# A change to a kernel

A Trainium2 kernel in raw Bass. Each change is traced through the code before it is run; then its result is given, and at the end why.

## The inputs

From the reference program:

~~~python
D_MODEL = 1024
BATCH = 1
SEQ = 256
DEPTH = 2
HEAD_DIM = 64
N_SB = 6
N_DSA = 6
N_IDX = 8
IDX_DIM = 64
TOPK_MAX = 256
N_HG = 4
HG_DK = 128
HG_DV = 64
D_FF = 4 * D_MODEL
ROPE_THETA = 500000.0
ROT_DIM = HEAD_DIM // 4
Q_BLOCK = 128
HG_CHUNK = 64
EPS = 1e-6
F_MIN = 1e-12
NEG = -1e30
W_SB = N_SB * HEAD_DIM
W_DSA = N_DSA * HEAD_DIM
W_HF = N_HG * HG_DK
W_HV = N_HG * HG_DV
IDX_SCALE = (IDX_DIM * N_IDX) ** -0.5
SPLITS = (W_SB, W_SB, W_SB,
          W_DSA, HEAD_DIM, HEAD_DIM,
          N_IDX * IDX_DIM, IDX_DIM, N_IDX,
          W_HF, W_HF, W_HV, W_HV,
          D_MODEL, D_MODEL, D_MODEL)
D_IN = sum(SPLITS)
DEPTH_2 = 1
MEM_LEN = 256
GRID_W = 64
NA_HEADS = D_MODEL // (2 * HEAD_DIM)
NA_WIN_ROWS = 8
NA_WIN_COLS = 16
DIL_PAIRS = ((128, 1), (512, 4), (2048, 16))
DIL_GROUPS = len(DIL_PAIRS)
DIL_HEADS_PER_GROUP = D_MODEL // (4 * HEAD_DIM)
DIL_HEADS = DIL_GROUPS * DIL_HEADS_PER_GROUP
DIL_BLOCK = 128
MEM_HEADS = 4
T5_BUCKETS = 32
T5_MAX_DIST = 1024
def setup_inputs(seed=0):
    out = dict(first_inputs(seed))
    for name, value in second_inputs(seed + 1).items():
        if name != "x":
            out[name + "_2"] = value
    return out
def setup_inputs(seed=0):
    import zlib
    import numpy as np
    out = dict(_drawn_inputs(seed))
    spreads = {}
    factors = {'norm_mix': 3.234,
     'qn_dsa': 5.829,
     'kn_dsa': 6.961,
     'hgrn_lb': 3.562,
     'hgrn_onorm': 4.469,
     'g_mix_2': 8.0,
     'qk_gain_2': 4.251,
     't5_table_2': 4.041,
     'g_mem_2': 8.0,
     'b_r1_2': 64.0,
     'b_r2_2': 34.768,
     'na_rpb_2': 4.558,
     'g_ffn_2': 8.0}
    for name, (base, spread) in spreads.items():
        noise = np.random.default_rng([zlib.crc32(name.encode()), seed]).standard_normal(out[name].shape)
        drawn = base * np.exp(spread * noise) if base else spread * noise
        out[name] = jnp.asarray(drawn.astype(out[name].dtype))
    for name, factor in factors.items():
        out[name] = (out[name] * factor).astype(out[name].dtype)
    return out
~~~

## The kernel

This version passes the check below. Parts that the changes do not touch are left out, as marked.

~~~python
import math
from contextlib import ExitStack
import numpy as np
import concourse.bass as bass
from concourse import mybir
F32 = mybir.dt.float32
U32 = mybir.dt.uint32
ALU = mybir.AluOpType
ACT = mybir.ActivationFunctionType
AX = mybir.AxisListType
P = 128
T = 256
NT = T // P
D = 1024
KD = D // P
DEPTH = 2
HD = 64
# ... lines 18 to 32 left out
RH = 18
# ... lines 34 to 45 left out
MSLOTS = 12
# ... lines 47 to 58 left out
FM = {n: (n, w - 1) for n, _, w in PROJ[-4:]}
# ... lines 60 to 81 left out
def block2_steps():
# ... lines 83 to 102 left out
    for u in range(6, 19):
        four = unit(u)
# ... lines 105 to 110 left out
ADDS = {"m1": ((0, 0, 1), (1, 1, 1)), "m4": ((0, 0, 1), (1, 0, 1)), "m5": ((0, 0, -1), (0, 1, 1)),
        "m2": ((1, 0, 1), (1, 1, -1)), "m7": ((0, 0, 1),), "m3": ((0, 1, 1), (1, 1, 1)), "m6": ((1, 1, 1),)}
DOWN_THERE = (("m7", "m2"), ("m3", "m6"))
UP_ORDER = ("m1", "m5", "m4", "m2", "m6", "m3", "m7")
UP_PLACE = {"m2": ("ux", 0), "m6": ("ux", 1), "m3": ("ux", 2), "m7": ("ux", 3),
            "m1": ("uy", 0), "m5": ("uy", 1), "m4": ("uy", 2)}
# ... lines 117 to 122 stand in the diff
    gates = iter([("g", m) for m in range(24 - LATE_GATES)])
    def g(n=1):
# ... lines 125 to 155 left out
class Banks:
# ... lines 157 to 160 left out
        self.at = {}
    def give(self, key, long=False, told=True):
        if long:
            b = RING + self.long_turn % 2
            self.long_turn += 1
        else:
            b = self.turn % self.ring
            self.turn += 1
        self.give_at(key, b, told)
    def give_at(self, key, b, told=True):
        assert key not in self.at, key
        self.at[key] = (b, self.uses[b], self.fulls[b] if told else None)
        self.uses[b] += 1
        self.fulls[b] += told
    def bank(self, key):
        return self.at[key][0]
    def full(self, key):
        b, _, f = self.at[key]
        return self.full_sem[b], f + 1
    def freed(self, key):
        b, u, _ = self.at[key]
        return self.free_sem[b], u + 1
# ... lines 183 to 185 left out
def build(nc, a, out):
    ctx = ExitStack()
    with ctx:
        ctx.enter_context(nc.allow_non_contiguous_dma(reason="parameter columns of a few KiB"))
        def sb(name, shape, dt=F32):
            return ctx.enter_context(nc.sbuf_tensor(name, shape, dt))
        def sem(name):
            return ctx.enter_context(nc.semaphore(name))
        CW = a["c_main"].shape[1]
# ... lines 195 to 198 left out
        hT = sb("hT", [P, KD, T])
        small = sb("small", [P, 512])
        REGION = 27584
        region = sb("region", [P, REGION + CW])
        cst = region[:, REGION:REGION + CW]
        class Cutter:
            def __init__(self, tile, end, at=0):
                self.tile, self.end, self.at = tile, end, at
            def cut(self, *dims):
                n = math.prod(dims)
                v = self.tile[:, self.at:self.at + n]
                self.at += n
                assert self.at <= self.end, self.at
                if len(dims) == 2:
                    v = v.rearrange("p (a b) -> p a b", a=dims[0])
                elif len(dims) == 3:
                    v = v.rearrange("p (a b c) -> p a b c", a=dims[0], b=dims[1])
                return v
# ... lines 217 to 241 left out
        ss, sd, rs = s_(7, NT), s_(7, NT), s_(7, NT)
# ... lines 243 to 255 left out
        A = Cutter(region, REGION)
        sqT, skT, sv = A.cut(3, T), A.cut(3, T), A.cut(NT, 384)
        dv = A.cut(NT, HD)
        at_RT = A.at
# ... lines 260 to 262 left out
        R = A.cut(NT, RH, HD)
        mixT = Cutter(region, REGION, at_R).cut(KD, T)
        E = [Cutter(region, REGION, at_R + 1024 * j).cut(N_HG, T) for j in range(2)]
# ... lines 266 to 271 left out
        hv, hgs = A.cut(NT, T), A.cut(NT, T)
        at_sbA = A.at + 768
        sbL = A.cut(N_SB, 384)
        at_rel = A.at
        rel = [A.cut(T) for _ in range(2)]
        score, negsel = A.cut(NT, T), A.cut(NT, T)
# ... lines 278 to 283 stand in the diff
        A.at += 768
        gT = A.cut(24, T)
        hR = gT[:, 0:8, :]
        at_hq = at_f - 1024
        mem_rows = Cutter(region, REGION, at_hq).cut(NT, D)
        memT = Cutter(region, REGION, at_f + 1024).cut(KD, T)
# ... lines 290 to 304 left out
        M.at = REGION - 4096
# ... lines 306 to 328 left out
        def prb2(u):
            if u % 3 == 0:
                return (own_flat if u < DIL_UNITS else hT_flat)[:, 0:1536]
# ... lines 332 to 337 stand in the diff
        t5_onehot, t5_tab = gT_flat[0:32, 2048:3584], gT_flat[0:32, 5120:5132]
        t5_rows = gT_flat[0:4, 3584:5120]
        def oT2(c):
# ... lines 341 to 372 left out
        psum = [ctx.enter_context(nc.psum_tensor(f"bank{b}", [P, 512], F32)) for b in range(8)]
# ... lines 374 to 379 left out
        bank_full = [sem(f"bank{b}_full") for b in range(8)]
        bank_free = [sem(f"bank{b}_free") for b in range(8)]
        slot_full = [sem(f"slot{j}_full") for j in range(MSLOTS)]
        (x_late_loaded, first_half_loaded, down_chunk_used, consts_loaded, x_loaded, first_loaded, eps_set, act_step, dve_step, ss_ready, ffn_squared, ffn_summed,
         rs_ready, diag_ready, log1p_ready, exp_z_ready, sp_ready, sba_ready, head_sums, head_std, R_ready, sig_ready, f_ready,
         logf_ready, level_exponents, level_exps, level_ready, o_sums, o_std, og_ready, rel_used, rowmax_ready,
         exps_ready, probs_ready, probsT_used, gates_ready, mix_ready, hid_ready, lb_shifted, lb_exps,
# ... lines 387 to 393 stand in the diff
             "logf_ready level_exponents level_exps level_ready o_sums o_std og_ready rel_used rowmax_ready "
             "exps_ready probs_ready probsT_used gates_ready mix_ready hid_ready lb_shifted lb_exps "
             "mem_loaded kv_stored kv_loaded dense_turned dense_hT t5_loaded t5_masked t5_stored t5_copied bias_loaded seg_squared seg_sums seg_std seg_normed "
# ... lines 397 to 403 stand in the diff
        NCH = len(chunks)
        chunk_at = {c[0]: n for n, c in enumerate(chunks)}
        arrive, slot_total = [], [0] * MSLOTS
        for n, c in enumerate(chunks):
            slot_total[n % SLOTS] += 16 * {"w_br": 3, "w_down": 2}.get(c[2], 1)
            arrive.append((slot_full[n % SLOTS], slot_total[n % SLOTS]))
# ... lines 410 to 414 left out
        def slot(n):
            return ring[:, n % SLOTS, :, :]
        bk = Banks(bank_full, bank_free)
        last_use = [None] * NCH
        def used(chunk, key):
            last_use[chunk_at[chunk]] = bk.full(key)
# ... lines 421 to 425 left out
        for l in range(DEPTH):
# ... lines 427 to 429 left out
            give_turns(l, "hT", 1)
            bk.give((l, "d", 1))
            used((l, "d"), (l, "d", 1))
            for n, _, w in projections(l)[1:-4]:
                if n == "hi":
                    bk.give((l, "rsb"))
# ... lines 436 to 444 stand in the diff
                    if s in FM.values():
                        used((l, s[0]), (l,) + s)
                elif s[0] == "g":
                    bk.give((l,) + s, long=s[1] in BESIDE_HEADS)
                    if s[1] % 4 == 3:
                        used((l, ("g", s[1] // 4)), (l,) + s)
# ... lines 451 to 620 left out
        N_MIX, N_MEM, N_MLP, N_P, N_FFN = (0, 3), 1, (2, 4), 5, 6
        ACT_TURNS = {n: (0, 1) if n in (N_MIX[1], N_P) else (0, 2) for n in range(N_FFN)}
# ... lines 623 to 627 left out
        def gate_weights(l, c):
            w = slot(chunk_at[(l, seven_chunk(c))])
            return [[w[:, 4 * kh:4 * kh + 4, 256 * fh:256 * fh + 256] for kh in range(2)] for fh in range(2)]
        def gate_sums(l, c):
            own_, a21 = own_quarters, gate_weights(l, c)[1][0]
# ... lines 633 to 638 stand in the diff
            v = slot(chunk_at[(l, ("down", c4))]).rearrange("p (h t n) f -> p h t n f", h=2, t=2)
            return [[v[:, h, :, n, :] for n in range(2)] for h in range(2)]
# ... lines 641 to 672 left out
        def load_expert_chunks(queue):
            for m in range(QUADS * QCH):
                if m >= MSLOTS:
                    queue.wait_ge(*exp_last[m - MSLOTS])
                elif EXP_SLOT[m] in (8, 9):
                    queue.wait_ge(*bk.freed((2, "dl", DIL_UNITS - 1, 1, 1)))
# ... lines 679 to 681 left out
                elif EXP_SLOT[m] in (6, 7):
                    queue.wait_ge(*bk.freed((2, "dl", NA_UNITS - 1, 0, 1)))
                elif EXP_SLOT[m] == HALVES:
                    queue.wait_ge(ffn_squared, 2 * NT)
                    queue.wait_ge(*bk.freed((2, "router", NT - 1)))
                elif EXP_SLOT[m] < SLOTS:
                    queue.wait_ge(*last_use[NCH - SLOTS + (EXP_SLOT[m] - NCH) % SLOTS])
                else:
                    queue.wait_ge(*bk.freed((2, "pair", KD - 1)))
# ... lines 691 to 693 left out
        def _(sp):
# ... lines 695 to 698 left out
            sp.dma_start(slot(0)[:, 0:4, :], first[:, 0:4, :]).then_inc(first_half_loaded, 16)
            sp.dma_start(x[:, :, 512:1024], rows[:, :, 512:1024]).then_inc(x_late_loaded, 16)
            sp.dma_start(slot(0)[:, 4:8, :], first[:, 4:8, :]).then_inc(arrive[0][0], 16)
            for n, (_, l, name, r0, kt, c0, w) in enumerate(chunks):
# ... lines 703 to 711 left out
                if name == "w_br":
                    k = 0
                    for part, kk in (("w_br_sb", 3), ("w_br_dsa", 3), ("w_br_hgrn", 2)):
                        src = a[part][l, :, c0:c0 + w].rearrange("(k p) n -> p k n", p=P)
                        sp.dma_start(s[:, k:k + kk, 0:w], src).then_inc(arrive[n][0], 16)
                        k += kk
                elif name == "w_down":
                    for h in range(2):
                        rows = slice(D_FF // 2 * h + r0, D_FF // 2 * h + r0 + 2 * P)
                        sp.dma_start(s[:, 4 * h:4 * h + 4, :].rearrange("p (t n) f -> p t (n f)", t=2),
                                     a[name][l, rows, :].rearrange("(t p) n -> p t n", p=P)).then_inc(arrive[n][0], 16)
                else:
                    src = a[name][l, r0:r0 + kt * P, c0:c0 + w].rearrange("(k p) n -> p k n", p=P)
                    sp.dma_start(s[:, 0:kt, 0:w], src).then_inc(arrive[n][0], 16)
# ... lines 726 to 738 left out
            for r in range(4):
                i, n = r % 2, r // 2
                sp.wait_ge(*bk.freed((2, "y", 2 * i + n)))
# ... lines 742 to 781 left out
        def _(pe):
            mm, turn = nc.tensor.matmul, nc.tensor.transpose
            def bank_of(key):
                if bk.at[key][1]:
                    pe.wait_ge(*bk.before(key))
                return psum[bk.bank(key)]
            def full(ins, key):
                ins.then_inc(bank_full[bk.bank(key)], 1)
            def arrived(chunk):
                n = chunk_at[chunk]
                pe.wait_ge(*arrive[n])
                return slot(n)
            def wait_freed(keys):
                last = {}
                for k in keys:
                    s, v = bk.freed(k)
                    last[bk.bank(k)] = max(v, last.get(bk.bank(k), 0))
                for b in sorted(last):
                    pe.wait_ge(bank_free[b], last[b])
# ... lines 801 to 827 left out
            def first_rows(n, keys, w, act):
# ... lines 829 to 835 left out
                if n == 0:
                    pe.wait_ge(*arrive[0])
# ... lines 838 to 843 left out
            def attention(at, kind, u):
# ... lines 845 to 867 left out
                elif kind == "dp":
# ... lines 869 to 872 left out
                    for g, (_, _, v) in enumerate(segs):
                        for kt in range(NT):
                            n = NT * g + kt
                            for hh in range(2):
                                c = 2 * T * g + T * hh + P * kt
# ... lines 878 to 883 stand in the diff
                s1, s2, s3, s4 = gate_sums(l, c)
                r1, r2, r3, r4 = [gate_rows_sums[c not in FM][:, j] for j in range(4)]
                left, right = {"m1": (a11, b11), "m2": (a12, b21), "m3": (s4, b22), "m4": (a22, r4),
                               "m5": (s1, r1), "m6": (s2, r2), "m7": (s3, r3)}[m]
                if t2 == 0:
# ... lines 889 to 894 left out
                    if m in GATE_ORDER[2:6]:
                        pe.wait_ge(quarter_sums_ready, 12 * l + 4 * SEVENS.index(c) + GATE_ORDER.index(m) - 1)
                if m in GATE_STARTS:
                    bank_of((l, GATE_STARTS[m], c, t2))
                name, place = UP_PLACE[m]
# ... lines 900 to 905 left out
            for l in range(DEPTH):
# ... lines 907 to 909 left out
                for name, cols, _ in projections(l)[1:7 if l == 0 else 6]:
# ... lines 911 to 917 left out
                    if name == "kv":
                        turn_half(N_MEM, 0)
# ... lines 920 to 925 stand in the diff
                                    raw_tile if name != "kv" else lambda k: memT[:, k, :], i)
                wait_freed([(l, "rsb")])
                for s in MIX:
# ... lines 929 to 1000 left out
                    elif kind == "hl":
# ... lines 1002 to 1005 left out
                        for h in range(2):
                            for i in range(NT):
                                hh, lo, c = 2 * hp + h, i * P, P * (2 * h + i)
                                left = (E[j % 2] if j < 8 else kT)[:, hh, lo:lo + P]
                                right = (E[j % 2] if j < 8 else hqT)[:, hh, lo:lo + P]
# ... lines 1011 to 1017 stand in the diff
                            o0, o1 = b[:, HD * h:HD * h + HD], b[:, T + HD * h:T + HD * h + HD]
                            mm(o0, attT[:, h, 0, :], v0, start=True, stop=True)
# ... lines 1020 to 1057 left out
                def up_product(c, t2, m):
                    (a11, a12), (a21, a22) = up_weights(l, c)
                    s = [up_sums[c % 2][:, j] for j in range(4)]
                    left, right = {"m1": (a11, b11), "m2": (a12, b21), "m3": (s[3], b22), "m4": (a22, h_sums[:, 3]),
                                   "m5": (s[0], h_sums[:, 0]), "m6": (s[1], h_sums[:, 1]), "m7": (s[2], h_sums[:, 2])}[m]
                    name, place = UP_PLACE[m]
# ... lines 1064 to 1073 left out
                pe.wait_ge(up_sums_ready, 8 * l + 1)
                pe.wait_ge(h_sums_ready, 4 * l + 1)
# ... lines 1076 to 1082 left out
                pe.wait_ge(h_sums_ready, 4 * l + 4)
# ... lines 1084 to 1086 left out
                for c in range(1, 8):
                    arrived((l, ("up", c)))
                    pe.wait_ge(up_sums_ready, 8 * l + c + 1)
# ... lines 1090 to 1094 left out
                for c4 in range(8):
                    arrived((l, ("down", c4)))
                    pe.wait_ge(*hid_done(l, 17 + 2 * c4))
                    pe.wait_ge(sums_ready, 8 * l + c4 + 1)
# ... lines 1099 to 1208 left out
            def expert_chunk(m):
# ... lines 1210 to 1213 left out
                four = wslot[j].rearrange("p k n -> p (k n)").rearrange("p (e f) -> p e f", e=4)
# ... lines 1215 to 1319 left out
        def _(act):
            A_ = nc.scalar.activation
            steps = [0]
            def link(ins):
                ins.then_inc(act_step, 1)
                steps[0] += 1
                act.wait_ge(act_step, steps[0])
            def read(key):
                act.wait_ge(*bk.full(key))
                return psum[bk.bank(key)]
            def free(ins, key):
                ins.then_inc(bank_free[bk.bank(key)], 1)
            def norm(n):
# ... lines 1333 to 1346 left out
                else:
                    link(t)
                    A_(sd[:, n, :], ss[:, n, :], ACT.Sqrt, bias=eps_c, scale=1.0 / D).then_inc(ss_ready, 1)
            def seg_square(j):
                buf, col, nh, g, sc, c = segments[j]
                w = nh * HD
                for i in range(NT):
                    keys = [(0, "kv", i)] if j == 0 else \
                        [(2, "p", cc, i) for cc in range(col // 512, (col + w - 1) // 512 + 1)]
                    for k in keys:
                        act.wait_ge(*bk.freed(k))
# ... lines 1358 to 1362 left out
            def seg_sqrt(j):
                nh = segments[j][2]
                act.wait_ge(seg_sums, j + 1)
                A_(seg_sd[:, :, 0:nh], seg_ss[:, :, 0:nh], ACT.Sqrt, bias=eps_c, scale=1.0 / HD).then_inc(seg_std, 1)
            def attention(at, kind, u):
                segs, i, _ = at.duos[u]
                U, w = at.first + u, T * len(at.duos[u][0])
                if kind == "dl":
                    if len(at.parts(u)) > 1:
                        act.wait_ge(rowmax_ready, at.in_parts(u))
                    for hh in range(2):
                        if len(at.parts(u)) == 1:
                            act.wait_ge(*bk.freed((at.tag, "dl", u, 0, hh)))
# ... lines 1376 to 1379 left out
                elif kind == "dt":
                    if U >= 2:
                        act.wait_ge(probsT_used, U - 1)
                    for g in range(len(segs)):
                        key = (at.tag, "dt", u, g)
                        free(A_(at.prT[U % 2][:, 2 * T * g:2 * T * g + 2 * T], read(key)[:, :], ACT.Copy), key)
                elif kind == "dp" and u % 2 == 1:
# ... lines 1387 to 1392 stand in the diff
                act.wait_ge(rs_ready, N_MIX[l] + 1)
                r_ = [rs[:, N_MIX[l], i:i + 1] for i in range(NT)]
                for i in range(NT):
# ... lines 1396 to 1405 stand in the diff
                    A_(R[:, i, 17, :], b[:, 0:HD], ACT.Copy, scale=r_[i])
                    free(A_(iw[:, i, :], b[:, HD:HD + N_IDX], ACT.Copy, scale=rs_idx[:, l, i:i + 1]), (l, "ik", i))
                if l == 0:
                    norm(N_MEM)
                    act.wait_ge(rs_ready, N_MEM + 1)
                    for i in range(NT):
                        free(A_(mem_kv[:, i, :], read((0, "kv", i))[:, :], ACT.Copy, scale=rs[:, N_MEM, i:i + 1]),
# ... lines 1413 to 1422 stand in the diff
                    act.wait_ge(lb_shifted, 1)
                    A_(lb_e, lb_e, ACT.Exp).then_inc(lb_exps, 1)
                    seg_square(0)
                    seg_sqrt(0)
                for s in MIX:
# ... lines 1428 to 1432 left out
                    elif kind == "gc":
                        A_(gate_corners[s[2]][:, 6, :], read((l, "gy") + s[1:])[:, 0:P], ACT.Copy).then_inc(seven_m1_copied, 1)
                    elif kind == "gf":
                        c, t2 = s[1:]
                        act.wait_ge(*bk.freed((l, "gy", c, t2)))
# ... lines 1438 to 1441 left out
                    elif kind == "gs":
                        n = 24 - LATE_GATES
                        for m in range(n):
                            act.wait_ge(*bk.freed((l, "g", m)))
# ... lines 1446 to 1458 stand in the diff
                            t = A_(sbL[:, h, :], read((l, "z", h))[:, 0:384], ACT.Abs)
                        link(t)
                        two = sbL[:, 2 * s[1]:2 * s[1] + 2, :]
                        A_(two, two, ACT.Exp, scale=-1.0).then_inc(exp_z_ready, 1)
# ... lines 1463 to 1469 left out
                    elif kind == "u":
                        two = sbL[:, 2 * s[1]:2 * s[1] + 2, :]
                        for h in (2 * s[1], 2 * s[1] + 1):
                            act.wait_ge(*bk.freed((l, "u", h)))
# ... lines 1474 to 1489 left out
                    elif kind == "on":
                        act.wait_ge(o_sums, l + 1)
                        A_(sd8, ss8, ACT.Sqrt, bias=eps_c, scale=1.0 / HD).then_inc(o_std, 1)
# ... lines 1493 to 1498 left out
                for n in range(16):
                    c, t2 = n // 2, n % 2
                    A_(corners[t2][:, 6, :], read((l, "uy", c, t2))[:, 0:P], ACT.Copy).then_inc(m1_copied, 1)
                    act.wait_ge(*bk.freed((l, "uy", c, t2)))
                    four = corners[t2][:, 0:4, :]
                    link(A_(four, four, ACT.Relu))
                    A_(tiles[:, c, t2], four.rearrange("p (f i) t -> p f (i t)", f=2), ACT.Square).then_inc(hid_ready, 1)
# ... lines 1506 to 1542 left out
            A_(sd[:, N_FFN, :], ss[:, N_FFN, :], ACT.Sqrt, bias=eps_c, scale=1.0 / D).then_inc(ss_ready, 1)
            act.wait_ge(rs_ready, N_FFN + 1)
            act.wait_ge(*bk.full((2, "h2T", 3)))
            for i in range(NT):
                A_(x[:, i, :], x[:, i, :], ACT.Copy, scale=rs[:, N_FFN, i:i + 1]).then_inc(h_rows_ready, 1)
# ... lines 1548 to 1550 left out
            for q in range(QUADS):
                A_(quad_hid, read((2, "up", q, 0))[:, :], ACT.Sigmoid).then_inc(experts_up, 1)
# ... lines 1553 to 1560 left out
            with act.If(more > 0):
# ... lines 1562 to 1566 left out
                with act.Fori(0, ROUNDS) as it:
                    for e in range(2):
                        for m in range(4):
# ... lines 1570 to 1574 left out
                            A_(sgm[m % 2], psum[m][:, 0:T], ACT.Sigmoid).then_inc(sig2_ready, 1)
        @block.vector
        def _(dve):
            V = nc.vector
            steps = [0]
            def link(ins):
                ins.then_inc(dve_step, 1)
                steps[0] += 1
                dve.wait_ge(dve_step, steps[0])
            def read(key):
                dve.wait_ge(*bk.full(key))
                return psum[bk.bank(key)]
            def free(ins, key):
                ins.then_inc(bank_free[bk.bank(key)], 1)
            def own(key):
                dve.wait_ge(*bk.freed(key))
            def bc(ap, dims):
                return ap.broadcast_to([P] + dims)
            def norm(n):
# ... lines 1594 to 1605 left out
                if n in N_MIX:
# ... lines 1607 to 1610 left out
                    V.tensor_scalar(rs_idx[:, l, :], rs[:, n, :], IDX_SCALE, None, ALU.mult).then_inc(rs_ready, 1)
                else:
                    V.tensor_copy(sd[:, n, :], rs[:, n, :]).then_inc(rs_ready, 1)
# ... lines 1614 to 1637 left out
            def attention(at, kind, u):
# ... lines 1639 to 1641 left out
                if kind == "dl":
# ... lines 1643 to 1647 left out
                    if len(parts) == 1:
                        for hh in range(2):
                            key = (at.tag, "dl", u, 0, hh)
                            free(V.tensor_tensor_reduce(out=p[:, w * hh:w * hh + w], in0=read(key)[:, 0:T], in1=bias[hh][0],
                                                        scale=-1.0, scalar=3.0e38, op0=ALU.add, op1=ALU.min,
# ... lines 1653 to 1692 left out
            def up_weight_sums(l, c):
                dve.wait_ge(*arrive[chunk_at[(l, ("up", c))]])
                (a11, a12), (a21, a22) = up_weights(l, c)
                s1, s2, s3, s4 = [up_sums[c % 2][:, j] for j in range(4)]
# ... lines 1697 to 1699 left out
                V.tensor_tensor(s4, a12, s2, ALU.subtract).then_inc(up_sums_ready, 1)
            def up_row_sums(l, half):
# ... lines 1702 to 1705 left out
                if half == 0:
                    V.tensor_tensor(t1, b12, b11, ALU.subtract).then_inc(h_sums_ready, 1)
                else:
                    dve.wait_ge(h_sums_ready, 4 * l + 1)
                    V.tensor_tensor(t2, b22, t1, ALU.subtract).then_inc(h_sums_ready, 1)
                    V.tensor_tensor(t3, b22, b12, ALU.subtract).then_inc(h_sums_ready, 1)
                    dve.wait_ge(h_sums_ready, 4 * l + 2)
                    V.tensor_tensor(t4, t2, b21, ALU.subtract).then_inc(h_sums_ready, 1)
            def up_corners(l, c, t2):
# ... lines 1715 to 1717 left out
                eight = corners[t2].rearrange("p (a b) t -> p a b t", a=2)
                pairs = corners[t2].rearrange("p (a b) t -> p a b t", b=2)
                m5, m4 = y_[:, P:2 * P], y_[:, 2 * P:3 * P]
                dve.wait_ge(m1_copied, 16 * l + 2 * c + t2 + 1)
                link(V.tensor_tensor(eight[:, :, 0, :], bc(corners[t2][:, 6, :].unsqueeze(1), [2, P]),
                                     x_[:, 0:T].rearrange("p (a t) -> p a t", a=2), ALU.add))
                free(V.tensor_tensor(eight[:, :, 1, :], bc(corners[t2][:, 4, :].unsqueeze(1), [2, P]),
                                     x_[:, T:2 * T].rearrange("p (a t) -> p a t", a=2), ALU.add), (l, "ux", c, t2))
# ... lines 1726 to 1731 stand in the diff
                s1, s2, s3, s4 = gate_sums(l, c)
                n = 12 * l + 4 * SEVENS.index(c)
                V.tensor_tensor(s1, a21, a22, ALU.add).then_inc(quarter_sums_ready, 1)
                dve.wait_ge(quarter_sums_ready, n + 1)
                V.tensor_tensor(s2, s1, a11, ALU.subtract).then_inc(quarter_sums_ready, 1)
                V.tensor_tensor(s3, a11, a21, ALU.subtract).then_inc(quarter_sums_ready, 1)
                dve.wait_ge(quarter_sums_ready, n + 2)
                V.tensor_tensor(s4, a12, s2, ALU.subtract).then_inc(quarter_sums_ready, 1)
            def gate_row_sums(late):
                (b11, b12), (b21, b22) = h_quarters()
                r1, r2, r3, r4 = [gate_rows_sums[late][:, j] for j in range(4)]
# ... lines 1743 to 1745 left out
                V.tensor_tensor(r4, r2, b21, ALU.subtract).then_inc(row_sums_ready, 1)
            def gate_corner_sums(l, c, t2):
# ... lines 1748 to 1751 left out
                eight = gate_corners[t2].rearrange("p (a b) t -> p a b t", a=2)
                pairs = gate_corners[t2].rearrange("p (a b) t -> p a b t", b=2)
                m5, m4 = y_[:, P:2 * P], y_[:, 2 * P:3 * P]
# ... lines 1755 to 1763 left out
            def down_sums(l, c4):
                dve.wait_ge(*arrive[chunk_at[(l, ("down", c4))]])
# ... lines 1766 to 1775 left out
                V.tensor_tensor(bsum[:, 4], b21, b22, ALU.add)
                V.tensor_tensor(asum[:, 0], a11, a22, ALU.add)
                V.tensor_tensor(asum[:, 1], a21, a22, ALU.add)
                V.tensor_tensor(asum[:, 2], a11, a12, ALU.add)
                V.tensor_tensor(asum[:, 3], a21, a11, ALU.subtract)
                V.tensor_tensor(asum[:, 4], a12, a22, ALU.subtract).then_inc(sums_ready, 1)
            for l in range(DEPTH):
# ... lines 1783 to 1789 stand in the diff
                for i in range(NT):
# ... lines 1791 to 1796 stand in the diff
                for i in range(NT):
                    t = V.tensor_tensor(R[:, i, 0:7, :], R[:, i, 0:7, :], bc(r14[:, i, :].unsqueeze(2), [7, HD]), ALU.mult)
                link(t)
                for i in range(NT):
                    V.tensor_tensor(R[:, i, 0:N_DSA, :], R[:, i, 0:N_DSA, :],
# ... lines 1802 to 1817 left out
                dve.wait_ge(*bk.full((l, "rsb")))
                rsb = psum[bk.bank((l, "rsb"))][:, 0:T].unsqueeze(1)
                for k in (0, 4):
# ... lines 1821 to 1833 stand in the diff
                    seg_norm(0)
                for s in MIX:
                    kind, key = s[0], (l,) + s
                    if kind == "rt" and s[1] % 2 == 1:
                        free(V.tensor_copy(RT[:, s[1], :], read(key)[:, 0:T]), key)
                    elif kind == "hq":
                        dve.wait_ge(sig_ready, 6 * l + s[1] + 3)
# ... lines 1841 to 1847 left out
                    elif kind == "ln":
                        for c in range(3):
# ... lines 1850 to 1857 left out
                            V.tensor_tensor(two, two, bc(sbmask.unsqueeze(1), [2, 384]), ALU.mult).then_inc(sp_ready, 1)
# ... lines 1859 to 1878 left out
                    elif kind == "ix":
                        i, j = s[1], s[2]
                        n = l * 16 + 8 * i + j
                        dve.wait_ge(*bk.freed(key))
# ... lines 1883 to 1900 left out
                    elif kind == "lv":
# ... lines 1902 to 1904 left out
                        elif j == 2:
                            dve.wait_ge(*bk.full((l, "hx")))
                        else:
                            dve.wait_ge(*bk.full((l, "hl", j - 2, 1)))
# ... lines 1909 to 2196 left out
    cols.append(np.eye(P, dtype=f))
# ... lines 2198 to 2234 left out
~~~

## The check

Each version is built for the chip and then run in the instruction-level simulator with its race detector on. The run must end, and the outputs must be finite and agree with the reference within bounds. A version can fail by a data race, a semaphore race, a deadlock, NaN or inf, wrong values, a read of memory that it has not written, or a refusal by the build. The simulator fills memory that was never written with NaN and refuses most reads of bytes that still belong to an earlier tile. The race detector takes semaphore waits and drains, with what follows from them, as order. Queue order serves between TensorE's matmuls and transposes, except in the row-tile case below; on another engine it does not order a compute instruction's write after an earlier compute instruction's read, whatever the distance. It also counts as data races, when nothing orders them, two engines on one PSUM bank and 32-partition quadrant, reads included; two matmuls from different row tiles of one tiling mode into one bank and quadrant; and two Pool instructions in which different Q7 cores both read or both write the same 16 partitions, the cores being counted from each operand's start partition. A wait on an engine's compute instruction covers its earlier compute instructions. Most reads of SBUF or PSUM bytes last written under another tensor's name are refused, padding included.

## Change 1, to the kernel above

~~~diff
--- before.py
+++ after.py
@@ -117,6 +117,11 @@
 UP_ENDS = {"m7": "ux", "m4": "uy"}
 LATE_GATES = 8
 GATE_ORDER = ("m1", "m2", "m5", "m6", "m7", "m3", "m4")
+ROW_SEVENS = ("iq", "hh")
+ROW_PLACE = {"m1": ("ty0", 0), "m5": ("ty0", 1), "m2": ("tx0", 0), "m6": ("tx0", 1), "m3": ("tx1", 0), "m7": ("tx1", 1),
+             "m4": ("ty1", 0)}
+ROW_STARTS = {"m1": "ty0", "m2": "tx0", "m7": "tx1", "m4": "ty1"}
+ROW_ENDS = {"m5": "ty0", "m6": "tx0", "m3": "tx1", "m4": "ty1"}
 SEVENS = ("hf", 4, 5)
 GATE_STARTS, GATE_ENDS = {"m1": "gy", "m2": "gx"}, {"m3": "gx", "m4": "gy"}
 def mixer_steps():
@@ -278,6 +283,7 @@
         at_os = A.at
         osT, odT, ohT = A.cut(3, T), A.cut(3, T), A.cut(2, T)
         prb = [Cutter(region, REGION, at_sbA + 512 * j).cut(512) for j in range(3)]
+        at_prT = A.at
         prT = [A.cut(512) for _ in range(2)]
         at_hsg = A.at
         hsg = [Cutter(region, REGION, at_hsg + 256 * j).cut(T) for j in range(2)]
@@ -332,6 +338,8 @@
             return xn2_flat[:, 0:1536] if u % 3 == 1 else PP[:, 0, 1536:3072]
         own_quarters = own_flat.rearrange("p (j k n) -> p j k n", j=4, k=4)
         low_quarters = Cutter(region, REGION).cut(2, 4, 256)
+        prT_quarter = Cutter(region, REGION, at_prT).cut(4, 256)
+        row_corners = Cutter(region, REGION, at_RT).cut(8, 256)
         gate_rows_sums = [Cutter(region, REGION, at).cut(4, 4, P) for at in (at_os, at_R)]
         gate_corners = [Cutter(region, REGION, at_f + 1024 + 1024 * j).cut(8, P) for j in range(2)]
         gT_flat = gT.rearrange("p m t -> p (m t)")
@@ -387,7 +395,7 @@
          mem_loaded, kv_stored, kv_loaded, dense_turned, dense_hT, t5_loaded, t5_masked, t5_stored, t5_copied, bias_loaded, seg_squared, seg_sums, seg_std, seg_normed,
          router_shifted, router_exps, gates_made, gateT_ready, gate_stored, aT_ready, sig2_ready,
          dense_rows, out_stored, na_stored, zeros_set, picks_made, pick_ready, put0_ready, h_rows_ready, overflow_known, experts_up, dense_step, expert_chunk_used, sums_done,
-         sums_ready, neg_rs_ready, up_sums_ready, h_sums_ready, m1_copied, last_half_loaded,
+         sums_ready, neg_rs_ready, up_sums_ready, h_sums_ready, m1_copied, last_half_loaded, row_quarter_sums, raw_row_sums, row_m1_copied, rows_copied, row_corners_used,
          quarter_sums_ready, row_sums_ready, seven_m1_copied, seven_sigmoids) = [sem(n) for n in (
              "x_late_loaded first_half_loaded down_chunk_used consts_loaded x_loaded first_loaded eps_set act_step dve_step ss_ready ffn_squared ffn_summed "
              "rs_ready diag_ready log1p_ready exp_z_ready sp_ready sba_ready head_sums head_std R_ready sig_ready f_ready "
@@ -397,7 +405,7 @@
              "router_shifted router_exps gates_made gateT_ready gate_stored aT_ready sig2_ready "
              "dense_rows out_stored na_stored zeros_set "
              "picks_made pick_ready put0_ready h_rows_ready overflow_known experts_up dense_step expert_chunk_used sums_done "
-             "sums_ready neg_rs_ready up_sums_ready h_sums_ready m1_copied last_half_loaded "
+             "sums_ready neg_rs_ready up_sums_ready h_sums_ready m1_copied last_half_loaded row_quarter_sums raw_row_sums row_m1_copied rows_copied row_corners_used "
              "quarter_sums_ready row_sums_ready seven_m1_copied seven_sigmoids").split()]
         gate_row = [sem(f"gate_row{j}") for j in range(2)]
         chunks = chunks_of_layer(0) + chunks_of_layer(1) + chunks_of_block2()
@@ -436,9 +444,17 @@
                 if n == "kv":
                     give_turns(2, "memT", 0)
                     give_turns(2, "memT", 1)
-                for m in range(w):
-                    bk.give((l, n, m))
-                used((l, n), (l, n, w - 1))
+                if n in ("iq", "hi"):
+                    fam = "iq" if n == "iq" else "hh"
+                    for m in GATE_ORDER:
+                        if m in ROW_STARTS:
+                            bk.give((l, ROW_STARTS[m], fam))
+                    for part in (("iq",) if n == "iq" else ("hi", "hg")):
+                        used((l, part), (l, "ty1", fam))
+                elif n != "hg":
+                    for m in range(w):
+                        bk.give((l, n, m))
+                    used((l, n), (l, n, w - 1))
             for s in MIX:
                 if s[0] in ("rt", "ix", "hl", "hx", "ho", "oht", "o") or s[0] in FM:
                     bk.give((l,) + s)
@@ -633,6 +649,18 @@
             if c in ("hf", 4):
                 return own_[:, 0], own_[:, 1], a21, own_[:, 2]
             return own_[:, 3], low_quarters[:, 0], a21, low_quarters[:, 1]
+        def row_weights(l, c):
+            if c == "iq":
+                w = slot(chunk_at[(l, "iq")])
+                return [[w[:, 4 * kh:4 * kh + 4, 256 * fh:256 * fh + 256] for kh in range(2)] for fh in range(2)]
+            return [[slot(chunk_at[(l, n)])[:, 4 * kh:4 * kh + 4, 0:256] for kh in range(2)] for n in ("hi", "hg")]
+        def row_weight_sums(l, c):
+            a21 = row_weights(l, c)[1][0]
+            if c == "iq":
+                return own_quarters[:, 0], own_quarters[:, 1], a21, own_quarters[:, 2]
+            return own_quarters[:, 3], low_quarters[:, 0], a21, prT_quarter
+        def raw_quarters():
+            return [[hR[:, 4 * kh:4 * kh + 4, P * i:P * i + P] for i in range(NT)] for kh in range(2)]
         def h_quarters():
             return [[hT[:, 4 * kh:4 * kh + 4, P * i:P * i + P] for i in range(NT)] for kh in range(2)]
         def down_weights(l, c4):
@@ -878,6 +906,28 @@
                                 t = mm(b[HD * hh:HD * hh + HD, i * P:(i + 1) * P], v[hh][kt], at.prT[U % 2][:, c:c + P],
                                        start=(n == 0), stop=(n == last))
                     t.then_inc(probsT_used, 1)
+            def row_products(l, c):
+                (a11, a12), (a21, a22) = row_weights(l, c)
+                (b11, b12), (b21, b22) = raw_quarters()
+                s1, s2, s3, s4 = row_weight_sums(l, c)
+                r1, r2, r3, r4 = [gate_rows_sums[0][:, j] for j in range(4)]
+                for part in (("iq",) if c == "iq" else ("hi", "hg")):
+                    arrived((l, part))
+                for n, m in enumerate(GATE_ORDER):
+                    left, right = {"m1": (b11, a11), "m2": (b21, a12), "m3": (b22, s4), "m4": (r4, a22),
+                                   "m5": (r1, s1), "m6": (r2, s2), "m7": (r3, s3)}[m]
+                    if n == 2:
+                        pe.wait_ge(raw_row_sums, l + 1)
+                    if 2 <= n < 6:
+                        pe.wait_ge(row_quarter_sums, 8 * l + 4 * ROW_SEVENS.index(c) + n - 1)
+                    if m in ROW_STARTS:
+                        bank_of((l, ROW_STARTS[m], c))
+                    name, place = ROW_PLACE[m]
+                    b = psum[bk.bank((l, name, c))][:, 256 * place:256 * place + 256]
+                    for k in range(4):
+                        t = mm(b, left[:, k, :], right[:, k, :], start=(k == 0), stop=(k == 3))
+                    if m in ROW_ENDS:
+                        full(t, (l, ROW_ENDS[m], c))
             def gate_product(l, c, t2, m):
                 (a11, a12), (a21, a22) = gate_weights(l, c)
                 (b11, b12), (b21, b22) = h_quarters()
@@ -920,6 +970,10 @@
                         turn_half(N_MEM, 1)
                         turned(N_MEM, 0)
                         turned(N_MEM, 1)
+                    if name in ("iq", "hi"):
+                        row_products(l, "iq" if name == "iq" else "hh")
+                    if name in ("iq", "hi", "hg"):
+                        continue
                     w = arrived((l, name))
                     for i in range(NT):
                         token_major((l, name, i), w[:, :, 0:cols],
@@ -1011,7 +1065,8 @@
                                 t = mm(b[:, c:c + P], left, right, start=True, stop=True)
                         full(t, key)
                     elif kind == "ho":
-                        wait_freed([(l, "hi", 0), (l, "hi", 1), (l, "hx"), (l, "hl", 8, 0), (l, "hl", 8, 1)])
+                        pe.wait_ge(rows_copied, 2 * l + 2)
+                        wait_freed([(l, "hx"), (l, "hl", 8, 0), (l, "hl", 8, 1)])
                         b = bank_of(key)
                         for h in range(N_HG):
                             v0, v1 = hv[:, 0, HD * h:HD * h + HD], hv[:, 1, HD * h:HD * h + HD]
@@ -1387,6 +1442,10 @@
                     act.wait_ge(probsT_used, U + 1)
                     key = (at.tag, "pair", u // 2)
                     free(A_(at.pair_out(u // 2), psum[bk.bank(key)][:, 0:T], ACT.Copy), key)
+            def row_m1(l, c):
+                A_(row_corners[:, 6, :], read((l, "ty0", c))[:, 0:256], ACT.Copy).then_inc(row_m1_copied, 1)
+                act.wait_ge(*bk.freed((l, "ty1", c)))
+                return row_corners[:, 0:4, :].rearrange("p (f i) n -> p f i n", f=2)
             act.wait_ge(eps_set, 1)
             for l in range(DEPTH):
                 norm(N_MIX[l])
@@ -1396,10 +1455,10 @@
                     b = read((l, "d", i))
                     A_(R[:, i, 0:7, :], b[:, 0:448].rearrange("p (h d) -> p h d", h=7), ACT.Copy, scale=r_[i])
                     free(A_(dv[:, i, :], b[:, 448:512], ACT.Copy, scale=r_[i]), (l, "d", i))
+                four = row_m1(l, "iq")
                 for i in range(NT):
-                    b = read((l, "iq", i))
-                    free(A_(R[:, i, 8:16, :], b[:, :].rearrange("p (h d) -> p h d", h=8), ACT.Copy, scale=r_[i]),
-                         (l, "iq", i))
+                    t = A_(R[:, i, 8:16, :].rearrange("p (f h) d -> p f (h d)", f=2), four[:, :, i, :], ACT.Copy, scale=r_[i])
+                t.then_inc(rows_copied, 1)
                 for i in range(NT):
                     b = read((l, "ik", i))
                     A_(R[:, i, 16, :], b[:, 0:HD], ACT.Copy, scale=r_[i])
@@ -1413,10 +1472,12 @@
                              (0, "kv", i))
                 act.wait_ge(head_sums, l + 1)
                 A_(sd14, ss14, ACT.Sqrt, bias=eps_c, scale=1.0 / HD).then_inc(head_std, 1)
+                four = row_m1(l, "hh")
                 for i in range(NT):
-                    free(A_(hv[:, i, :], read((l, "hi", i))[:, 0:T], ACT.Copy, scale=r_[i]), (l, "hi", i))
+                    t = A_(hv[:, i, :], four[:, 0, i, :], ACT.Copy, scale=r_[i])
+                t.then_inc(rows_copied, 1)
                 for i in range(NT):
-                    A_(hsg[i], read((l, "hg", i))[:, 0:T], ACT.Sigmoid, scale=r_[i]).then_inc(sig_ready, 1)
+                    A_(hsg[i], four[:, 1, i, :], ACT.Sigmoid, scale=r_[i]).then_inc(sig_ready, 1)
                 for i in range(NT):
                     free(A_(sv[:, i, :], read((l, "sv", i))[:, 0:384], ACT.Copy, scale=r_[i]), (l, "sv", i))
                 if l == 0:
@@ -1446,13 +1507,18 @@
                         A_(gT[:, 0:n, :], gT[:, 0:n, :], ACT.Sigmoid).then_inc(gates_ready, 1)
                     elif kind == "hq":
                         m = s[1]
-                        act.wait_ge(*bk.freed((l, "hg", m) if m < 2 else (l, "hq", m - 2)))
+                        if m < 2:
+                            act.wait_ge(row_corners_used, l + 1)
+                        else:
+                            act.wait_ge(*bk.freed((l, "hq", m - 2)))
                         A_(hsg[m % 2], read(key)[:, 0:T], ACT.Sigmoid).then_inc(sig_ready, 1)
                     elif kind == "sk":
                         free(A_(skT[:, s[1], :], read(key)[:, 0:T], ACT.Copy), key)
                     elif kind == "sq":
                         free(A_(sqT[:, s[1], :], read(key)[:, 0:T], ACT.Copy, scale=HD ** -0.5), key)
                     elif kind == "rt" and s[1] % 2 == 0:
+                        if s[1] == 0:
+                            act.wait_ge(row_corners_used, l + 1)
                         free(A_(RT[:, s[1], :], read(key)[:, 0:T], ACT.Copy), key)
                     elif kind == "z":
                         for h in (2 * s[1], 2 * s[1] + 1):
@@ -1726,6 +1792,40 @@
                 own((l, "ux", c, t2))
                 V.tensor_tensor(pairs[:, 0:2, 1, :], eight[:, :, 1, :], bc(m5.unsqueeze(1), [2, P]), ALU.add)
                 free(V.tensor_tensor(corners[t2][:, 2, :], corners[t2][:, 5, :], m4, ALU.subtract), (l, "uy", c, t2))
+            def quarter_sums_of_rows(l, c):
+                for part in (("iq",) if c == "iq" else ("hi", "hg")):
+                    dve.wait_ge(*arrive[chunk_at[(l, part)]])
+                (a11, a12), (a21, a22) = row_weights(l, c)
+                s1, s2, s3, s4 = row_weight_sums(l, c)
+                n = 8 * l + 4 * ROW_SEVENS.index(c)
+                V.tensor_tensor(s1, a21, a22, ALU.add).then_inc(row_quarter_sums, 1)
+                dve.wait_ge(row_quarter_sums, n + 1)
+                V.tensor_tensor(s2, s1, a11, ALU.subtract).then_inc(row_quarter_sums, 1)
+                V.tensor_tensor(s3, a11, a21, ALU.subtract).then_inc(row_quarter_sums, 1)
+                dve.wait_ge(row_quarter_sums, n + 2)
+                V.tensor_tensor(s4, a12, s2, ALU.subtract).then_inc(row_quarter_sums, 1)
+            def raw_sums(l):
+                (b11, b12), (b21, b22) = raw_quarters()
+                r1, r2, r3, r4 = [gate_rows_sums[0][:, j] for j in range(4)]
+                link(V.tensor_tensor(r1, b12, b11, ALU.subtract))
+                link(V.tensor_tensor(r2, b22, r1, ALU.subtract))
+                V.tensor_tensor(r3, b22, b12, ALU.subtract)
+                V.tensor_tensor(r4, r2, b21, ALU.subtract).then_inc(raw_row_sums, 1)
+            def row_corner_sums(l, c):
+                if c == "hh":
+                    dve.wait_ge(rows_copied, 2 * l + 1)
+                dve.wait_ge(row_m1_copied, 2 * l + 1 + ROW_SEVENS.index(c))
+                eight = row_corners.rearrange("p (a b) n -> p a b n", a=2)
+                pairs = row_corners.rearrange("p (a b) n -> p a b n", b=2)
+                for b, key in ((0, (l, "tx0", c)), (1, (l, "tx1", c))):
+                    free(V.tensor_tensor(eight[:, :, b, :], bc(row_corners[:, (6, 4)[b], :].unsqueeze(1), [2, 256]),
+                                         read(key).rearrange("p (a n) -> p a n", a=2), ALU.add), key)
+                    own(key)
+                m5 = psum[bk.bank((l, "ty0", c))][:, 256:512]
+                free(V.tensor_tensor(pairs[:, 0:2, 1, :], eight[:, :, 1, :], bc(m5.unsqueeze(1), [2, 256]), ALU.add),
+                     (l, "ty0", c))
+                free(V.tensor_tensor(row_corners[:, 2, :], row_corners[:, 5, :], read((l, "ty1", c))[:, 0:256], ALU.subtract),
+                     (l, "ty1", c))
             def gate_weight_sums(l, c):
                 dve.wait_ge(*arrive[chunk_at[(l, seven_chunk(c))]])
                 (a11, a12), (a21, a22) = gate_weights(l, c)
@@ -1783,7 +1883,13 @@
                 norm(N_MIX[l])
                 if l == 0:
                     norm(N_MEM)
-                for n in ("d", "iq", "ik"):
+                for j in ACT_TURNS[N_MIX[l]]:
+                    own((l, "hT", j))
+                raw_sums(l)
+                quarter_sums_of_rows(l, "iq")
+                row_corner_sums(l, "iq")
+                dve.wait_ge(rows_copied, 2 * l + 1)
+                for n in ("d", "ik"):
                     for i in range(NT):
                         dve.wait_ge(*bk.freed((l, n, i)))
                 q7 = R[:, :, 0:7, :]
@@ -1791,6 +1897,7 @@
                     t = V.tensor_tensor(sq14[:, i], R[:, i, 0:7, :], R[:, i, 0:7, :], ALU.mult)
                 link(t)
                 V.tensor_reduce(ss14, sq14, AX.X, ALU.add).then_inc(head_sums, 1)
+                quarter_sums_of_rows(l, "hh")
                 dve.wait_ge(head_std, l + 1)
                 link(V.reciprocal(r14, sd14))
                 link(V.tensor_scalar(r14[:, :, 0:N_DSA], r14[:, :, 0:N_DSA], HD ** -0.5, None, ALU.mult))
@@ -1821,13 +1928,14 @@
                     t = V.tensor_tensor(hT[:, k:k + 4, :], hR[:, k:k + 4, :], bc(rsb, [4, T]), ALU.mult)
                 free(t, (l, "rsb"))
                 own((l, "rsb"))
+                gate_weight_sums(l, "hf")
+                row_corner_sums(l, "hh")
                 gate_row_sums(0)
-                gate_weight_sums(l, "hf")
                 for i in range(NT):
                     dve.wait_ge(sig_ready, 6 * l + i + 1)
-                    free(V.scalar_tensor_tensor(out=hgs[:, i, :], in0=read((l, "hg", i))[:, 0:T],
-                                                scalar=rs[:, N_MIX[l], i:i + 1], in1=hsg[i], op0=ALU.mult, op1=ALU.mult),
-                         (l, "hg", i))
+                    t = V.scalar_tensor_tensor(out=hgs[:, i, :], in0=row_corners[:, 2 + i, :],
+                                               scalar=rs[:, N_MIX[l], i:i + 1], in1=hsg[i], op0=ALU.mult, op1=ALU.mult)
+                t.then_inc(row_corners_used, 1)
                 if l == 0:
                     lower_bounds()
                     seg_sum(0)
~~~

### Trace

1. Hunks in order.
 - Tables: `ROW_SEVENS`, `ROW_PLACE`, `ROW_STARTS`, `ROW_ENDS` describe a seven-product scheme for `iq` and for the pair `hi`/`hg`.
 - `at_prT`, `prT_quarter` (1024 floats over both `prT`), and `row_corners` (2048 floats at `at_RT`).
 - Five new semaphores, added in the same place in both lists.
 - Bank plan: `ty0, tx0, tx1, ty1` replace the banks of `iq`, `hi` and `hg`; `used` is changed with them.
 - Helpers `row_weights`, `row_weight_sums`, `raw_quarters`.
 - PE: `row_products`; `iq`/`hi`/`hg` skip `token_major`; `ho` waits on `rows_copied`.
 - ACT: `row_m1`; copies to `R`, `hv` and `hsg` now come from `row_corners`; `hq` and `rt` get a `row_corners_used` wait.
 - DVE: `quarter_sums_of_rows`, `raw_sums`, `row_corner_sums`, the new call order, and `hgs` from `row_corners`.

2. Is the algebra right? s1=a21+a22, s2=s1-a11, s3=a11-a21, s4=a12-s2; r1=b12-b11, r2=b22-r1, r3=b22-b12, r4=r2-b21. The products are m1=a11b11, m2=a12b21, m3=s4b22, m4=a22r4, m5=s1r1, m6=s2r2, m7=s3r3. The wanted corners are c11=m1+m2, c12=m1+m6+m5+m3, c21=m1+m6+m7-m4, c22=m1+m6+m7+m5.

3. Do the indices give these? `eight` has index 4a+b. At b=0, indices 0 and 4 become m1 + (m2, m6), since `tx0` holds m2 then m6. At b=1, indices 1 and 5 become row 4 + (m3, m7), since `tx1` holds m3 at place 0. `pairs[:, 0:2, 1, :]` is rows 1 and 3, receiving rows 1 and 5 plus m5: c12 and c22. Row 2 is row 5 minus m4: c21. Rows 0..3 are therefore 2f+i, which matches `"p (f i) n -> p f i n"`. For `hh`, f=1 is `hg`, so `row_corners[:, 2 + i, :]` is right.

4. Matmul shapes: left `[128, 128]` tokens, right `[128, 256]`, output 256 fp32 columns at 0 or 256 of a bank. m5 starts in `ty0` after m1 finished there. The Trainium skill's PSUM page says the first matmul's flag clears bits of the whole bank, not data, so m1 stays readable. m1's group is closed, so nothing later should add to it.

5. Quarter sums against PE waits. Layer 1, `hh`: n=8+4=12, increments to 13, 14, 15, 16. PE waits `8 * l + 4 * 1 + n - 1`: m5 13, m6 14, m7 15, m3 16. The in-place s3 writes a21 after a wait for s1, which read a21; s4 reads s2 after a wait for n+2. No product reads a21. For layer 0 `iq` the values are 1..4. The count holds.

6. Is `raw_sums` ordered? `link` follows r1 and r2; r3 reads neither; r4 carries the increment, and PE's wait covers r3. It reads `hR`. ACT's share is covered by `own((l, "hT", j))`. DVE's own turn copies stand in left-out lines, as do the waits that follow them in `norm`. The printed `rs_idx` operation reads `rs` at the end of `norm`, but the guard between is not shown. This stays open.

7. Bank counts. Each new bank gets one `full` (m5, m6, m3, m4) and one `free`. Give order ty0, tx0, tx1, ty1 equals the PE `bank_of` order m1, m2, m7, m4. `ty0` is read by ACT, then by DVE after `row_m1_copied`, so the two readers do not overlap. DVE reads m5 there under that same wait, after ACT awaited the full count. Each addition has one PSUM input, which is legal for VectorE.

8. `row_corner_sums` read-after-write: `own(key)` after each of the first two additions waits on that addition's own bank increment. Row 4 and rows 1, 5 are complete before their readers. ACT then waits for `ty1` freed, the last operation, which covers the earlier ones. The Trainium skill's warning about same-engine reads on VectorE is thus met.

9. Reuse of `row_corners` from `iq` to `hh`. DVE waits `rows_copied` 2l+1 before overwriting rows 0..3. ACT overwrites row 6 only after `ty1` of `iq` was freed, after DVE's read of row 6. `row_m1_copied` thresholds are 1, 2, 3, 4. In layer 1, ACT's first write waits on a PE bank filled after all layer-0 uses of `RT`.

10. Deadlock? DVE: `iq` corners, wait `rows_copied`, `head_sums`, `hh` quarter sums, `head_std`, `rsb`, `hf` weight sums, `hh` corners. ACT: `iq` m1 and copies, `ik`, `kv`, wait `head_sums`, `head_std`, `hh` m1. Each wait points at something already issued. The `hf` sums before the `hh` corners need a chunk whose slot may await `ty1` of `hh`; PE fills that without any free from the `hh` corners if the four ring banks are distinct. The ring size is left out, but two banks are kept for long keys, which suits it.

11. Weight slots: `last_use` for `iq`, `hi` and `hg` is `full` of `ty1`. PE had then waited for s4, so DVE's reads and in-place writes are covered. The DMA refill is ordered.

12. Scratch reuse. `hf` sums overwrite `own_quarters` 0..2, last read by the `iq` products; DVE waited for `iq`'s `ty1`. `gate_row_sums(0)` overwrites the r rows only after `hh`'s `ty1` full; the new order exists for that. `hh` uses `own_quarters[3]`, `low_quarters[0]` and `prT_quarter`, so it may overlap `iq`. `low_quarters[0]` is floats 0..1023, under `sqT`/`skT`; those ACT writes follow ACT's `hh` work. `prT` is written in attention, later. Whether `sq14` or the rope scratch lies at `at_os`, `at_prT` or `at_RT` is in left-out lines.

13. `hv` and `hsg`: PE's `ho` waits `rows_copied` 2l+2, the second increment of the layer. `hq` with m<2 waits `row_corners_used`, so `hsg` is not overwritten under DVE's read. `sig_ready` still counts 2+4=6 per layer.

14. `RT` over `row_corners`. ACT's `rt` 0 waits `row_corners_used`, which covers its later rows. DVE writes odd rows: row 1 was last read by ACT's `hv` copy, covered by `sig_ready` 6l+1. Row 3 was read by DVE's own `hgs` operation at i=1; DVE's `rt` 3 needs some wait covering it. One exists if DVE's `hq` step (`sig_ready` 6l+3, which follows ACT's `row_corners_used` wait) or any `link` lies between. The mixer order is left out, so it is not shown broken.

15. Remaining keys: the printed users of `(l, "iq", i)`, `(l, "hi", i)`, `(l, "hg", m)` are all replaced. The `R` destination, heads 8:16 as `f (h d)`, is `[P, 2, 256]`, equal to its source.

16. Weighing. No printed line shows a fault. The riskiest new access is the overwrite of the r rows while PE may use them, closed by `read((l, "ty1", c))` inside `row_corner_sums` before `gate_row_sums(0)`. What remains is possible: an unordered DVE write to `RT` row 3, or a hidden alias, either a data race. Forecast: it passes.

Verdict before the run: it passes the check (chance of passing: 70 in 100).

### Result

The version deadlocked.

~~~text
DeadlockException: Deadlock detected!
simulate(): machine quiescent with 20 timeline(s) still parked — deadlock:
  core 0 I-519: parked on SemWait { wait: SyncWait { sync_type: semaphore, id: 181, ant_name: Some("seg_normed"), wait_mode: sem_ge_imm, wait_value: Some(1), wait_reg: None }, receive_overhead_ns: 8 }
  core 0 I-624: parked on SemWait { wait: SyncWait { sync_type: semaphore, id: 209, ant_name: Some("raw_row_sums"), wait_mode: sem_ge_imm, wait_value: Some(1), wait_reg: None }, receive_overhead_ns: 12 }
  core 0 I-6447: parked on SemWait { wait: SyncWait { sync_type: semaphore, id: 100, ant_name: Some("bank0_full"), wait_mode: sem_ge_imm, wait_value: Some(2), wait_reg: None }, receive_overhead_ns: 8 }
  core 0 I-66: parked on SemWait { wait: SyncWait { sync_type: semaphore, id: 103, ant_name: Some("bank3_full"), wait_mode: sem_ge_imm, wait_value: Some(2), wait_reg: None }, receive_overhead_ns: 0 }
[cut]
~~~

## Trying a fix

`raw_row_sums >= 1` is the PE wait in `row_products(0, "iq")` before m5. With six ring banks and four `hT` turns (likely), `bank0_full >= 2` is ACT's read of `ty0` in `row_m1`, and `bank3_full >= 2` is the weight queue's wait for `ty1`. DVE's own line is likely in the cut part. DVE calls `norm(N_MEM)` before the added `raw_sums(l)`, but ACT's `norm(N_MEM)`, which posts `ss_ready`, follows `row_m1(l, "iq")`, and PE turns `memT` only at `kv`, after `iq`. So DVE's memory norm waits for PE's `memT` turns and for ACT, ACT for m5 and PE for `raw_sums`. The added `row_m1` and PE wait close the cycle. One repair is to finish DVE's `iq` work before its memory norm; moving DVE's call after `row_corner_sums(l, "iq")` does this and matches the order on PE and ACT.

~~~diff
--- before.py
+++ after.py
@@ -1882,6 +1882,4 @@
             for l in range(DEPTH):
                 norm(N_MIX[l])
-                if l == 0:
-                    norm(N_MEM)
                 for j in ACT_TURNS[N_MIX[l]]:
                     own((l, "hT", j))
@@ -1889,4 +1887,6 @@
                 quarter_sums_of_rows(l, "iq")
                 row_corner_sums(l, "iq")
+                if l == 0:
+                    norm(N_MEM)
                 dve.wait_ge(rows_copied, 2 * l + 1)
                 for n in ("d", "ik"):
~~~

`raw_sums` now depends only on the mixer norm and its turns, so PE can finish `iq`, ACT can copy and reach its memory norm, and DVE joins it there. The order of `rs_ready` counts stays the same. The move removes waits that stood between the DVE turns and `raw_sums`, and the hang may have hidden an alias of scratch, the open `RT` row 3 order or a bank cycle around the `hf` sums. A pass is somewhat more likely than not. Chance of passing: 60 in 100.

The patched version passed the check.

The pass confirms the cure: Vector's `iq` sums and corners no longer stand behind `norm(N_MEM)`. The patched version was not run on a chip. Nothing of the change is given up; layer 0's memory norm on Vector is only issued later. The run does not prove the bank readings, which rest on a ring size and a number of `hT` turns guessed from left-out lines. No other printed place shows the same slip.

## Why change 1 failed

The deciding rule comes from the code: each stream issues in order, and a wait blocks everything behind it. Before the change PE's `iq` products went through `token_major` and needed no Vector sums, so `norm(N_MEM)` could stand early on Vector without harm. A chip would hang too: the Trainium skill's page on debugging hangs lists unsatisfiable semaphore waits as a cause.

The trace in hindsight. Step 10 went wrong. Its Vector list begins "DVE: `iq` corners, wait `rows_copied`", leaving out the `norm(N_MEM)` that stands before them as context in the diff. Its ACT list puts `kv` after `iq` but omits the `norm(N_MEM)` between. "Each wait points at something already issued" was thus claimed over incomplete lists. Step 16's "No printed line shows a fault" falls with it, and its list of what remained possible named only data races and no deadlock.

The printed code was enough to raise the question: both calls of `norm(N_MEM)`, and PE's `turn_half(N_MEM, 1)` under `name == "kv"`, stand in the printed lines. The wait inside Vector's `norm` is left out. That it needs ACT's `ss_ready` is read from ACT's side and from the pass after moving that call alone.

Step 6 examined only the data order of `raw_sums`, never what delays its issue. The possible race on `RT` row 3 in step 14 rests on code that the patch leaves alone. The patched version passed the race detector, so the detector found no such race there.

To carry over. When a change makes one engine wait in mid-stream for a result of another, list every call ahead of that result on its engine, helpers such as `norm` included. Check that none needs work which the waiting engine issues only after the new wait, or which a third engine issues only after a wait that depends on it.
